# A change to a kernel

A Trainium2 kernel in raw Bass. Each change is traced through the code before it is run; then its result is given, and at the end why.

## The inputs

From the reference program:

~~~python
D_MODEL = 1024
BATCH = 1
SEQ = 1024
DEPTH = 1
PLE_DIM = 256
D_CONF = D_MODEL // 2
D_SC = D_MODEL // 2
N_GROUPS_CONF = 8
N_GROUPS_SC = 8
CONF_KERNEL = 31
SC_KERNEL = 3
FFN_KERNEL = 3
D_FF = 2816
EPS = 1e-6
W_IN_COLS = 2 * D_CONF + 3 * D_SC + 2 * D_MODEL
GRID_W = 64
CTX_LEN = 256
D_MIX = D_MODEL
D_ATTN = D_MIX // 2
D_POOL = D_MIX - D_ATTN
MLA_HEADS = 4
QK_NOPE_DIM = 128
QK_ROPE_DIM = 64
QK_HEAD_DIM = QK_NOPE_DIM + QK_ROPE_DIM
V_HEAD_DIM = D_ATTN // MLA_HEADS
Q_LORA_RANK = 256
KV_LORA_RANK = 128
ROPE_AXIS_DIM = QK_ROPE_DIM // 2
ROPE_BASE = 10000.0
POOL_WINDOWS = (2, 4, 8, 16)
POOL_GROUPS = len(POOL_WINDOWS)
POOL_GROUP_DIM = D_POOL // POOL_GROUPS
Q_BLOCK = 128
NORM_EPS = 1e-6
OFF_CQ = 0
OFF_CKV = OFF_CQ + Q_LORA_RANK
OFF_KR = OFF_CKV + KV_LORA_RANK
OFF_GA = OFF_KR + QK_ROPE_DIM
OFF_PIN = OFF_GA + D_ATTN
OFF_GP = OFF_PIN + D_POOL
D_IN_PROJ = OFF_GP + D_POOL
_drawn_inputs = setup_inputs
def setup_inputs(seed=0):
    out = dict(first_inputs(seed))
    for name, value in second_inputs(seed + 1).items():
        if name != "x":
            out[name + "_2"] = value
    return out
def setup_inputs(seed=0):
    import zlib
    import numpy as np
    out = dict(_drawn_inputs(seed))
    spreads = {}
    factors = {'b_gate': 8.0,
     'conv_a_b': 4.79,
     'ln_a_g': 3.21,
     'ln_a_b': 8.0,
     'conv_f_b': 6.214,
     'g_ple': 7.987,
     'ctx_2': 8.0,
     'c_ctx_2': 8.0,
     'b_mod_2': 5.488,
     'norm_g_2': 3.107,
     'q_lora_g_2': 8.0,
     'w_uq_2': 4.478,
     'kv_lora_g_2': 8.0,
     'q_norm_g_2': 8.0,
     'k_norm_g_2': 8.0,
     'pool_scale_2': 4.412}
    for name, (base, spread) in spreads.items():
        noise = np.random.default_rng([zlib.crc32(name.encode()), seed]).standard_normal(out[name].shape)
        drawn = base * np.exp(spread * noise) if base else spread * noise
        out[name] = __import__('jax').numpy.asarray(drawn.astype(out[name].dtype))
    for name, factor in factors.items():
        out[name] = (out[name] * factor).astype(out[name].dtype)
    return out
~~~

## The kernel

This version passes the check below. Parts that the changes do not touch are left out, as marked.

~~~python
import concourse.bass as bass
from concourse import mybir
from contextlib import ExitStack
F32 = mybir.dt.float32
F32R = mybir.dt.float32r
ALU = mybir.AluOpType
ACT = mybir.ActivationFunctionType
AX = mybir.AxisListType
P = 128
S = 1024
D = 1024
KD = D // P
H = 512
# ... lines 14 to 22 left out
CTX = 256
NKEY = S + CTX
KT = NKEY // P
HEADS, NOPE, ROPE, VD = 4, 128, 64, 128
QH = NOPE + ROPE
# ... lines 28 to 40 left out
COL = {}
# ... lines 42 to 129 left out
def build_program(nc, A, out, ydram, fdram, gdram, sdram):
    KB4 = 4096
    TB = 4160
    def at(name, shape, dtype, offset):
        return nc.alloc_sbuf_tensor_at(name, shape, dtype, offset=offset)
# ... lines 135 to 139 left out
    o_xbh = o_xal + 8 * KB4
# ... lines 141 to 144 left out
    o_t = o_c + 3648
# ... lines 146 to 152 left out
    XBh = at("xb_hi", [P, 8, S], F32R, o_xbh)
    XBl = at("xb_lo", [P, 8, S], F32R, o_xbl)
    R = at("resid", [P, 8, S], F32, o_r)
    ident = at("ident", [P, P], F32, o_c)
    ones = at("ones", [P, P], F32, o_c + 512)
    tab = at("tab", [P, 3 * P], F32, o_c + 1024)
    small = at("small", [P, 128], F32, o_c + 2560)
# ... lines 160 to 207 left out
    dgck = at("diag_ckv", [P, KT, P], F32, o_xah + 2 * KB4)
    CKh = at("ck_hi", [P, NKEY], F32R, o_r + 1024)
    CKl = at("ck_lo", [P, NKEY], F32R, o_r + 6144)
    CQh = at("cq_hi", [P, 2, S], F32R, o_r + 11264)
    CQl = at("cq_lo", [P, 2, S], F32R, o_r + 19456)
    krot = at("k_rot", [ROPE, NKEY], F32, o_r + 27648)
    ckvT = at("ckv_t", [P, NKEY], F32, o_t)
    krT = at("kr_t", [ROPE, NKEY], F32, o_t + 5120)
    sqkr = at("sq_kr", [ROPE, NKEY], F32, o_t + 10240)
    U3 = at("u3", [P, NKEY], F32, o_t + 15360)
# ... lines 218 to 220 left out
    inv = at("inv_cnt", [P, S], F32, o_t + 5120)
    pl = at("pooled", [P, S], F32, o_t)
    sgp = at("silu_gate_p", [P, S], F32, o_t + 9216)
    QNh = at("qn_hi", [P, S], F32R, o_xbh)
    QNl = at("qn_lo", [P, S], F32R, o_xbh + 4096)
    QRs = at("qr_hi_lo", [P, S], F32R, o_xbh + 8192)
    KNh = at("kn_hi", [P, NKEY], F32R, o_xbh + 12288)
    KNl = at("kn_lo", [P, NKEY], F32R, o_xbh + 17408)
    KRs = at("kr_hi_hi", [P, NKEY], F32R, o_xbh + 22528)
# ... lines 230 to 239 stand in the diff
    ybuf = at("y_back", [P, 8, S], F32, o_xbh)
    yout = at("out_t", [P, 2, S], F32, o_t)
    onat = at("out_nat", [P, 2, 8, P], F32, o_t + 2 * KB4)
    otr = at("out_token_raw", [P, 8, S], F32, o_r)
    otl = at("out_token_lo", [P, 8, S], F32R, o_r)
    oth = at("out_token_hi", [P, 8, S], F32R, o_xbl)
    oc = [at(f"out_copies_{k}", [P, 3, H], F32, o_ex + 3 * H * 4 * k) for k in range(2)]
    PS = nc.alloc_psum_tensor("ps", [P, 4096], F32)
    ST, SC, MODB = 2048, 3584, 3072
    conv_ps = PS[:, 6 * H:8 * H]
    sems = {}
    def sem(name):
        name = GOES_ON[name][0] if name in GOES_ON else name
        if name not in sems:
            sems[name] = nc.alloc_semaphore(name)
        return sems[name]
# ... lines 256 to 259 left out
    def f32(ap):
        return ap.bitcast(F32)
    def col(name, k, p=P):
# ... lines 263 to 366 left out
    def sync_program(sp):
# ... lines 368 to 378 left out
        L = Lin(SLABS["glu"])
# ... lines 380 to 382 left out
        sp.dma_start(gbc[:, :], A["g_mix"][0:1, :].to_broadcast([P, D])).then_inc(sem("consts_in"), 16)
# ... lines 384 to 560 left out
        L = Lin(SLABS["mla_in"])
# ... lines 562 to 566 left out
        L = Lin(SLABS["ga"])
# ... lines 568 to 574 left out
        L = Lin(SLABS["pin"])
# ... lines 576 to 584 left out
        def head_slab(h):
# ... lines 586 to 589 left out
            sp.dma_start(q2[:, :, 0:QH],
                         w_q[:, h * QH:(h + 1) * QH].rearrange("(k p) n -> p k n", p=P)).then_inc(sem(f"head_w{h % 2}"), 16)
# ... lines 592 to 606 left out
        L = Lin(SLABS["out"])
# ... lines 608 to 635 left out
    def pool_program(pool, n_slabs):
# ... lines 637 to 690 left out
        for begin, end, lag in ((SLABS["mix_b"] + 2, SLABS["ffn"] + 4, 0), (SLABS["ple"], SLABS["mla_in"], 0),
# ... lines 692 to 719 left out
            if begin == SLABS["out"] + 2:
# ... lines 721 to 727 left out
                for h in range(HEADS):
                    for t in range(8):
# ... lines 730 to 733 left out
                        if h == HEADS - 1 and t % 2 == 1:
                            j = 4 + t // 2
                            pool.wait_ge(sem("nope_pe"), 2 * HEADS)
# ... lines 737 to 750 left out
    def tensor_program(pe):
        mm = nc.tensor.matmul
        def split_products(dst, whk, wlk, rhk, rlk, first, last, begun=None):
# ... lines 754 to 763 left out
        def gemm(job, slab, rh, rl, kts, wcol, new_slab=True, n=1024, each_k=None, waited=KD, order=None,
                 col0=0, p=P, begins=1, weights=None, between=None, read=None):
            if job.n or job.c >= 2:
                pe.wait_ge(pair_free[job.slot], job.half())
            if new_slab:
                pe.wait_ge(split_done, slab.val(1))
            cuts = [(a, min(a + H, n)) for a in range(0, n, H)]
            order = order or range(kts)
            for n_k, k in enumerate(order):
                if between is not None:
                    between(n_k)
                if each_k is not None and k < waited:
                    pe.wait_ge(each_k[0], each_k[1] + (k + 1))
                if weights is None:
                    w = slice(wcol(k), wcol(k) + P)
                    wh, wl = whi[0:p, slab.slot, w], wlo[0:p, slab.slot, w]
                else:
                    wh, wl = (x[0:p, wcol(k)[0], wcol(k)[1]] for x in weights)
                last = split_products(
                    [pair(job, a, b) for a, b in cuts], wh, wl,
                    [rh[0:p, k, col0 + a:col0 + b] for a, b in cuts],
                    [rl[0:p, k, col0 + a:col0 + b] for a, b in cuts],
                    k == order[0], k == order[-1], begins if new_slab and k == order[0] else None)
                if read is not None and k == read[0]:
                    last.then_inc(read[1], 1)
            last.then_inc(job_done, 1)
        def warm(n, bank=6):
# ... lines 791 to 793 left out
        def w8(k):
# ... lines 795 to 953 left out
        for m in range(KD):
# ... lines 955 to 961 left out
            gemm(Lin(JOBS["wo"] + m), Lin(SLABS["wo"] + m), XAh, XAl, KD, w8, each_k=(sem("mx_lo"), 0) if m == 0 else None)
        def ffn_down(c, between=None):
# ... lines 964 to 969 left out
            for m in range(KD):
                if between is not None:
                    between(m)
                gemm(J + m, L + m // per, hi, lo, kts, lambda k: k * (P * per) + (m % per) * P, new_slab=m % per == 0,
                     between=first_lows if (c, m) == (1, 0) else None,
# ... lines 975 to 983 left out
        J, L = Lin(JOBS["ffn"]), Lin(SLABS["ffn"])
# ... lines 985 to 990 left out
        gemm(J, L, XBh, XBl, KD, w8, each_k=(sem("fx_lo"), 0), between=up_sums)
        gemm(J + 1, L + 1, XBh, XBl, KD, w8, between=up_scale)
        gemm(J + 2, L + 2, XBh, XBl, KD, w8)
        gemm(J + 3, L + 3, XBh, XBl, KD, w8, read=(3, sem("b12_read")))
# ... lines 995 to 1030 left out
        J, L = Lin(JOBS["down0"]), Lin(SLABS["down"])
# ... lines 1032 to 1052 left out
        J, L = Lin(JOBS["ple"]), Lin(SLABS["ple"])
        gemm(J, L, XBh, XBl, KD, w8, each_k=(sem("fx_lo"), 8), between=end_sums)
# ... lines 1055 to 1085 left out
        J, L = Lin(JOBS["mla_in"]), Lin(SLABS["mla_in"])
# ... lines 1087 to 1095 left out
        gemm(J, L, hch, hcl, KD, w8, n=CTX, begins=None, between=entry_steps)
        broadcast(Q1[:, :].rearrange("p (t n) -> p t n", n=P), 8, 4)
        gemm(J + 1, L + 1, hch, hcl, KD, w8, n=CTX, begins=None)
        def key_tile(u, k):
# ... lines 1100 to 1102 left out
            return split_products([pair(j, 0, H), pair(j, H, S)], whi[:, u, w], wlo[:, u, w],
                                  [XBh[:, k, 0:H], XBh[:, k, H:S]], [XBl[:, k, 0:H], XBl[:, k, H:S]],
# ... lines 1105 to 1111 left out
                key_tile(1, k - 1)
        key_tile(0, 7).then_inc(job_done, 1)
        for k in range(5, 8):
            last = key_tile(1, k)
        last.then_inc(job_done, 1)
# ... lines 1117 to 1127 stand in the diff
        def lora_scales(n):
            if n == 2:
                pe.wait_ge(sem("krot_mul"), 1)
                broadcast(dgck[:, :, :], KT, 6)
# ... lines 1132 to 1138 stand in the diff
        for a in (0, H):
            last = mm(PS[0:ROPE, ST + a:ST + a + H], rotm[:, :], krT[:, a:a + H], start=True, stop=True)
        last.then_inc(sem("rot_pe"), 1)
        gemm(j + 2, L + 2, XBh, XBl, KD, w8)
        gemm(j + 3, L + 3, XBh, XBl, KD, w8, between=lora_scales)
        J, L = Lin(JOBS["pin"]), Lin(SLABS["pin"])
        for gq in range(4):
            gemm(J + gq, L + gq, XBh, XBl, KD, w8, begins=3 if gq == 2 else 1)
        J, L = Lin(JOBS["pool"]), Lin(SLABS["pool"])
        for n, gq in enumerate(GROUPS):
            gemm(J + 2 * n, L + n, XBh, XBl, KD, w8)
            pe.wait_ge(sem("branch2_lo"), n + 1)
            gemm(J + (2 * n + 1), None, XAh[:, 4 + gq:5 + gq, :], XAl[:, 4 + gq:5 + gq, :], 1,
                 lambda k: (gq, slice(0, P)), new_slab=False, weights=(wpoolh, wpooll))
        def three(out, wh, wl, rh, rl, first=True, final=True):
            f = mm(out, wh, rh, start=first, stop=False)
            mm(out, wh, rl, start=False, stop=False)
            return f, mm(out, wl, rh, start=False, stop=final)
        def key_product(h, c):
            w = slice(0, NOPE)
            slot = Lin(SLABS["heads"] + h).slot
            k = slice(H * c, min(H * (c + 1), NKEY))
            first, last = three(PS[:, k], whi[:, slot, w], wlo[:, slot, w], CKh[:, k], CKl[:, k])
# ... lines 1162 to 1197 stand in the diff
            a, k0, k1 = PT_CHUNKS[j]
            pe.wait_ge(sem("p_scaled"), GOES_ON["p_scaled"][1] + 4 * g + 2 * a + (1 if k0 == 0 else 2))
            if 6 * g + j >= 2:
                pe.wait_ge(sem("pt_lo"), 6 * g + j - 1)
            for k in range(k0, k1):
                o = H * (5 + j % 2) + (k - k0) * P
                last = nc.tensor.transpose(PS[:, o:o + P], Pr[a][:, k * P:(k + 1) * P], ident[:, :])
            last.then_inc(sem("pt_pe"), 1)
        def scores(g, a, k0, k1, sums=None):
            q = slice(P * (2 * (g % 4) + a), P * (2 * (g % 4) + a + 1))
            o = PS[:, NKEY * a + k0:NKEY * a + k1]
            k = slice(k0, k1)
            mm(o, QNh[:, q], KNh[:, k], start=True, stop=False)
            if sums is not None:
                query_sum(sums)
            mm(o, QNh[:, q], KNl[:, k], start=False, stop=False)
            if sums is not None:
                query_sum(sums + 1)
            mm(o, QNl[:, q], KNh[:, k], start=False, stop=False)
            if sums is not None:
                query_sum(sums + 2)
# ... lines 1219 to 1222 left out
        def pv(g, at_col=SC):
            h = g // 4
            pe.wait_ge(sem("v_lo"), 5 * (h // 2 + 1))
            if g >= 1:
                pe.wait_ge(sem("o_read"), g)
            o = PS[:, at_col:at_col + 2 * P]
            v = slice(VD * (h % 2), VD * (h % 2 + 1))
            for k in range(KT):
                if k % 4 == 0:
                    pe.wait_ge(sem("pt_lo"), 6 * g + 4 + k // 4)
# ... lines 1233 to 1239 left out
        for h in range(HEADS):
# ... lines 1241 to 1243 left out
            if h:
                pe.wait_ge(sem("s_read"), 8 * h)
# ... lines 1246 to 1255 left out
            query_product(h, 0, NOPE, 3)
            if h:
                turn(before, 3)
            query_product(h, 1, NOPE, 3).then_inc(sem("rope_pe"), 1)
            if h:
                turn(before, 4)
                pe.wait_ge(sem("o_read"), before)
            for c in range(2):
                pe.wait_ge(sem("kn_sq"), GOES_ON["kn_sq"][1] + 3 * h + 1 + 2 * c)
# ... lines 1265 to 1276 stand in the diff
                wv = slice(5 * P, 7 * P)
# ... lines 1278 to 1283 stand in the diff
                        mm(o, CKh[:, keys], whi[:, L.slot, wv], start=True, stop=False)
                        mm(o, CKh[:, keys], wlo[:, L.slot, wv], start=False, stop=False)
                        last = mm(o, CKl[:, keys], whi[:, L.slot, wv], start=False, stop=True)
                    last.then_inc(sem("v_pe"), 1)
            g = 4 * h
            pe.wait_ge(sem("qr_f"), GOES_ON["qr_f"][1] + h + 1)
            pe.wait_ge(sem("qr_lo"), h + 1)
            pe.wait_ge(sem("kr_lo"), 2)
            pe.wait_ge(sem("kn_lo"), GOES_ON["kn_lo"][1] + 3 * h + 3)
            pe.wait_ge(sem("qn_lo"), GOES_ON["qn_lo"][1] + 2 * h + 2)
            if h % 2 == 0:
# ... lines 1295 to 1311 stand in the diff
            scores(g, 1, 768, 1280).then_inc(sem("s_done"), 1)
            for g in range(4 * h + 1, 4 * h + 4):
                pe.wait_ge(sem("s_read"), 2 * g - 1)
                scores(g, 0, 0, 512)
                if g > 4 * h + 1:
# ... lines 1317 to 1321 left out
                pe.wait_ge(sem("s_read"), 2 * g)
# ... lines 1323 to 1333 left out
        J, L = Lin(JOBS["out"]), Lin(SLABS["out"])
# ... lines 1335 to 1347 left out
        def out_product(q, k):
# ... lines 1349 to 1357 left out
            if (q, k) == (0, 1):
                pe.wait_ge(sem("pt_lo"), 6 * 4 * HEADS)
            if (q, k) == (0, 2):
                pe.wait_ge(sem("o_read"), 4 * HEADS)
# ... lines 1362 to 1378 left out
        pe.wait_ge(sem("s_read"), 8 * HEADS)
# ... lines 1380 to 1413 left out
    var, sd, rcp = small[:, 0:16], small[:, 16:32], small[:, 32:48]
    ssq, c_ss = small[:, 48:56], small[:, 56:58]
    Gx, Gc, gfn = small[:, 64:72], small[:, 72:80], small[:, 80:88]
    rql, rqs = small[:, 88:96], small[:, 96:104]
    eps_col = small[:, 64:65]
# ... lines 1419 to 1425 stand in the diff
            act.wait_ge(sem("var"), count)
            fn(sd[:, 0:n], var[:, 0:n], ACT.Sqrt).then_inc(sem("sd"), 1)
        act.dma_start(ident[:, :], A["ident"]).then_inc(sem("consts_in"), 16)
        act.dma_start(rotm[:, :], A["rotate"]).then_inc(sem("consts_in"), 16)
        act.wait_ge(sem("consts_set"), 2)
        fn(sd[:, 12:13], ones[:, 0:1], ACT.Sqrt)
        def x_square(t):
            act.wait_ge(*((sem("load_in0"), 16), (sem("load_in1"), 16), (sem("xn_in2"), 16), (sem("load_in0"), 32), (sem("load_in1"), 32))[t if t < 2 else t // 2 + 1])
            fn(sqj[t % 2][:, :], xn[:, t, :], ACT.Square, accum_out=ssq[:, t:t + 1]).then_inc(sem("n1_sq"), 1)
        def x_root(t):
            act.wait_ge(sem("row_var"), t + 1)
            fn(sd[:, t:t + 1], var[:, t:t + 1], ACT.Sqrt).then_inc(sem("row_sd"), 1)
# ... lines 1438 to 1455 left out
        for b, bin_ in enumerate(ROWS):
            r = 0
            for name, n in bin_:
                src = A[name]
                if name in ("q_norm_g_2", "k_norm_g_2"):
                    act.dma_start(rows[r:r + 1, b, :], src[0:1, 0:P]).then_inc(sem("rows_in"), 16)
                    act.dma_start(rows[r + 1:r + 2, b, 0:ROPE], src[0:1, P:QH]).then_inc(sem("rows_in"), 16)
# ... lines 1463 to 1476 left out
        def token_hi2(n, k0, c0, subs):
            act.wait_ge(sem("tok_dve"), subs)
            fn(XBh[:, k0:k0 + 4, c0:c0 + H], hraw[:, k0:k0 + 4, c0:c0 + H], ACT.Copy).then_inc(sem("tok_hi"), 1)
# ... lines 1480 to 1503 left out
        def win_activations(p):
# ... lines 1505 to 1508 left out
            elif kind == "cv":
                act.wait_ge(sem("pair_dve"), pair_dve(p))
                fn(T[2 + t % 2][:, 0:S], T[1][:, 0:S], ACT.Copy, scale=col("conv_b_w", t)).then_inc(sem("pair_act"), 1)
            elif kind == "gate":
                bias = [tab[:, COL["b_gate"] + t + j:COL["b_gate"] + t + j + 1] for j in range(2)]
                fn(pd[p % 2][:, 0:H], win_bank(p, 4), ACT.Sigmoid, bias=bias[1]).then_inc(sem("pair_act"), 1)
                act.wait_ge(sem("win_add"), 3 * p + 2)
                fn(pd[p % 2][:, H:S], pd[p % 2][:, H:S], ACT.Sigmoid, bias=bias[1]).then_inc(sem("pair_act"), 1)
                act.wait_ge(sem("win_add"), 3 * p + 3)
                fn(pc[p % 2][:, 0:S], pc[p % 2][:, 0:S], ACT.Sigmoid, bias=bias[0]).then_inc(sem("pair_act"), 1)
        def short_hi(c):
            k0, c0 = S_PLACE[c]
            act.wait_ge(sem("win_done"), WIN_AT[NWP - 1, (6, 5)[c]] + 1)
            fn(XBh[:, k0:k0 + 4, c0:c0 + H], gpad[:, :, H * c:H * (c + 1)], ACT.Copy).then_inc(sem("tok_hi"), 1)
# ... lines 1523 to 1571 left out
        for i in range(4):
# ... lines 1573 to 1575 left out
            fn(T[2 + i % 2][:, 0:S], conv[:, i, :], ACT.Square).then_inc(sem("ln_sq"), 1)
# ... lines 1577 to 1579 left out
        for i in range(4):
            act.wait_ge(sem("ln_n"), i + 1)
            fn(conv[:, i, :], conv[:, i, :], ACT.Silu, scale=col("ln_a_g", i), bias=col("ln_a_b", i)).then_inc(sem("a_silu"), 1)
            act.wait_ge(sem("a_silu"), i + 1)
            act.wait_ge(sem("win_done"), WIN_PRODUCTS)
            for c in range(2):
                k0, c0 = A_PLACE[c]
                fn(XBh[:, k0 + i, c0:c0 + H], conv[:, i, H * c:H * (c + 1)], ACT.Copy).then_inc(sem("branch_hi"), 1)
# ... lines 1588 to 1593 left out
        with act.Fori(0, KD // 2) as q:
            for u in range(2):
# ... lines 1596 to 1601 left out
                fn(tile(XBh, m), tile(R, m), ACT.Copy, scale=dcol("g_ffn", m)).then_inc(sem("fx_hi"), 1)
                settle(act)
                act.wait_ge(sem("ss_done"), q * 2 + (u + 1))
                fn(T[3][:, 0:S], tile(R, m), ACT.Square).then_inc(sem("fx_sq"), 1)
        def token_combs(ks):
            act.wait_ge(job_done, JOBS["ffn"])
            for k in ks:
                for to, u in ((2, 0), (1, 1)) if k < 4 else ((3, 0), (0, 1)):
                    fn(tcf[:, to, k % 4, :], R[:, k, H * u:H * (u + 1)], ACT.Copy, scale=col("g_ffn", k)).then_inc(sem("tc_act"), 1)
# ... lines 1611 to 1645 left out
        def comb_out(q, u, final=False):
# ... lines 1647 to 1662 left out
            fn(T[1][:, 0:S], T[0][:, 0:S], ACT.Identity, scale=dcol("conv_f_w", t), bias=dcol("conv_f_b", t)).then_inc(sem("fc_tap"), 1)
# ... lines 1664 to 1672 left out
        for c in range(NDC):
            if c >= 2:
                f_hi(c, range(4))
            if c == 0:
                for t in range(2):
# ... lines 1678 to 1682 left out
                    fn(rbc[:, :], cstage[:, t, :], ACT.Square, accum_out=c_ss[:, t:t + 1]).then_inc(sem("c_sq"), 1)
                act.wait_ge(sem("row_var"), 9)
                fn(sd[:, 8:10], var[:, 8:10], ACT.Sqrt).then_inc(sem("row_sd"), 1)
# ... lines 1686 to 1694 left out
        for m in range(KD):
            act.wait_ge(*free(Lin(JOBS["ffn_end"] + m)))
            fn(XBh[:, m, :], R[:, m, :], ACT.Copy, scale=col("g_ple", m)).then_inc(sem("fx_hi"), 1)
# ... lines 1698 to 1701 left out
            fn(T[1 + 2 * (m % 2)][:, 0:S] if m else rbc[:, :], R[:, m, :], ACT.Square).then_inc(sem("fx_sq"), 1)
# ... lines 1703 to 1709 left out
        for m in range(8):
            fn(ctxT[:, m, :], ctxT[:, m, :], ACT.Identity, scale=Gc[:, m:m + 1], bias=mod_sb[:, m, 1:2]).then_inc(sem("hc_f"), 1)
# ... lines 1712 to 1714 left out
        with act.Fori(0, KD - 1) as m:
# ... lines 1716 to 1720 left out
            fn(Q1[:, :], tile(R, m), ACT.Square).then_inc(sem("q12"), 1)
            fn(Q2[:, :], tile(R, m), ACT.Square, scale=dcol("g_final", m)).then_inc(sem("q12"), 1)
        for c in range(2):
# ... lines 1724 to 1729 left out
            fn(Q2[:, q], R[:, KD - 1, q], ACT.Square, scale=col("g_final", KD - 1)).then_inc(sem("q12"), 1)
        fn(T[1][ROPE:P, H + P:H + P + 1], ones[ROPE:P, 0:1], ACT.Sqrt)
        J = Lin(JOBS["mla_in"])
        def keys_out(j, a, b):
            act.wait_ge(job_done, j.val(1))
            fn(sqck[:, a:b], pair(j, 0, b - a), ACT.Square).then_inc(sem("lora_sq"), 1)
            fn(ckvT[:, a:b], pair(j, 0, b - a), ACT.Copy).then_inc(*one(free(j)))
        def rope_out(j, a, b):
            act.wait_ge(job_done, j.val(1))
            fn(sqkr[:, a:b], pair(j, 0, b - a, ROPE), ACT.Square).then_inc(sem("lora_sq"), 1)
            fn(krT[:, a:b], pair(j, 0, b - a, ROPE), ACT.Copy, scale=col("k_norm_g_2", 1, ROPE)).then_inc(*one(free(j)))
        root(16, 4)
        keys_out(J, S, NKEY)
        for m in range(8):
            if m == 2:
                rope_out(J + 1, S, NKEY)
            act.wait_ge(sem("h_n"), m + 1)
            fn(XBh[:, m, :], hT[:, m, :], ACT.Identity, bias=mod_sb[:, m, 0:1]).then_inc(sem("h_hi"), 1)
        keys_out(J + 2, 0, S)
        rope_out(J + 3, 0, S)
        for k in range(2):
            j = J + (4 + k)
# ... lines 1752 to 1757 stand in the diff
            fn(CQh[:, k, :], cqT[:, k, :], ACT.Copy, scale=col("q_lora_g_2", k)).then_inc(sem("cq_hi"), 1)
        for i in range(4):
            j = Lin(JOBS["ga"] + i)
            act.wait_ge(job_done, j.val(1))
            fn(ga[:, i, :], pair(j), ACT.Silu).then_inc(*one(free(j)))
            if i == 0:
                root(KT, 5)
# ... lines 1765 to 1776 left out
        for n, gq in enumerate(GROUPS):
# ... lines 1778 to 1783 left out
            act.dma_start(inv[:, :], A["inv_cnt"][gq:gq + 1, :].to_broadcast([P, S])).then_inc(sem("inv_in"), 16)
# ... lines 1785 to 1794 left out
        for v in range(2):
            fn(KRs[ROPE * v:ROPE * (v + 1), :], krot[:, :], ACT.Copy).then_inc(sem("kr_hi"), 1)
        def turned_hi(g, j):
            a, k0, k1 = ((0, 0, 4), (0, 4, 8), (0, 8, 10), (1, 0, 4), (1, 4, 8), (1, 8, 10))[j]
# ... lines 1799 to 1802 left out
            fn(PTh[:, k0:k1, P * a:P * (a + 1)], PS[:, o:o + (k1 - k0) * P].rearrange("p (t n) -> p t n", n=P),
               ACT.Copy).then_inc(sem("pt_hi_"), 1)
        def exponentials(g, a):
            t = 2 * (g % 4) + a
            act.wait_ge(sem("nbias"), 2 * g + a + 1)
            fn(Pr[a][:, :], Pr[a][:, :], ACT.Exp, scale=rqs[:, t:t + 1], bias=nbias[:, a:a + 1],
               accum_out=rsum4[:, t % 4:t % 4 + 1]).then_inc(sem("p_exp"), 1)
        for h in range(HEADS):
            before = 4 * h - 1
            for c in range(3):
                if h:
                    turned_hi(before, c)
                k = slice(H * c, min(H * (c + 1), NKEY))
                act.wait_ge(sem("kn_pe"), GOES_ON["kn_pe"][1] + 3 * h + c + 1)
                fn(KNh[:, k], PS[:, k], ACT.Copy, scale=col("k_norm_g_2", 0)).then_inc(sem("kn_hi"), 1)
# ... lines 1818 to 1824 stand in the diff
            fn(qwork[ROPE:P, :], PS[0:ROPE, 3 * H:5 * H], ACT.Square).then_inc(sem("qr_sq"), 1)
            if h:
                turned_hi(before, 4)
            act.wait_ge(sem("nope_pe"), 2 * h + 1)
            fn(QNh[:, 0:H], PS[:, 0:H], ACT.Copy, scale=col("q_norm_g_2", 0)).then_inc(sem("qn_hi"), 1)
            if h:
                turned_hi(before, 5)
            else:
                act.wait_ge(sem("kr_lo"), 1)
                fn(KRl[ROPE:P, :], f32(KRl[0:ROPE, :]), ACT.Copy).then_inc(sem("kr_lo"), 1)
                pool_high(7)
            act.wait_ge(sem("qn_lo"), GOES_ON["qn_lo"][1] + 2 * h + 1)
            fn(sqk[:, 0:H], PS[:, 0:H], ACT.Square).then_inc(sem("qn_sq"), 1)
            act.wait_ge(sem("nope_pe"), 2 * h + 2)
# ... lines 1839 to 1859 stand in the diff
                g = 4 * h + p
                if p:
                    for j in range(5):
                        turned_hi(g - 1, j)
# ... lines 1864 to 1869 left out
        act.wait_ge(sem("o_read"), 4 * HEADS)
# ... lines 1871 to 1925 left out
    def vector_program(dve):
        tt, ts, stt = nc.vector.tensor_tensor, nc.vector.tensor_scalar, nc.vector.scalar_tensor_tensor
        marks = [0]
        steps = [0]
        def link(ins):
            steps[0] += 1
            ins.then_inc(sem("chain"), 1)
            dve.wait_ge(sem("chain"), steps[0])
        def after_all(s, k):
            marks[0] += 1
            c = 58 + marks[0] % 6
            nc.vector.memset(small[:, c:c + 1], 0.0).then_inc(s, k)
        def rstd(n, width, cols, count, roots, dg=None, dcount=None, at_col=0, to=None, src=None):
            dve.wait_ge(sem("cols_pe"), cols)
            ts(var[:, 0:n], PS[:, SC + at_col:SC + at_col + n] if src is None else src, 1.0 / width, EPS, ALU.mult, ALU.add).then_inc(sem("var"), 1)
            dve.wait_ge(sem("sd"), count)
# ... lines 1942 to 1949 left out
        nc.vector.memset(ones[:, :], 1.0).then_inc(sem("consts_set"), 1)
# ... lines 1951 to 1953 left out
        def x_rcp(t):
            dve.wait_ge(sem("row_sd"), t + 1)
            nc.vector.reciprocal(rcp[:, t:t + 1], sd[:, t:t + 1]).then_inc(sem("chain"), 1)
# ... lines 1957 to 1960 left out
        for t in range(9):
            if t < 8:
# ... lines 1963 to 1965 left out
                stt(xs[:, t % 2, :], xn[:, t, :], rcp[:, t:t + 1], gbc[:, :], ALU.mult, ALU.mult).then_inc(sem("xs_ready"), 1)
# ... lines 1967 to 1979 left out
        def taps_of(a, b):
            for n in range(a, b):
# ... lines 1982 to 1987 left out
                if k == 0:
                    ts(conv_ps, source, col("conv_a_w", i), col("conv_a_b", i), ALU.mult, ALU.add).then_inc(sem("conv_tap"), 1)
# ... lines 1990 to 1992 left out
        def read_mod(g):
            dve.wait_ge(sem("mod_pe"), g + 1)
            n = 2 if g < 4 else 1
            bias = tab[:, COL["b_mod_2"] + 4 * g:COL["b_mod_2"] + 4 * g + 4]
            tt(mod_sb[:, 4 * g:4 * g + 4, 0:n], PS[:, SC + 64:SC + 72].rearrange("p (t n) -> p t n", n=2)[:, :, 0:n],
               bias.unsqueeze(2).to_broadcast([P, 4, n]), ALU.add).then_inc(sem("mod_read"), 1)
# ... lines 1999 to 2077 left out
        nc.vector.tensor_copy(tab[:, :], PS[:, SC:SC + 3 * P]).then_inc(sem("tab_ready"), 1)
# ... lines 2079 to 2183 left out
        def residual_tail(m, hi, lo, sq, gname, mval, sbase):
            dve.wait_ge(sem(hi), mval)
            stt(tile(XBl, m), tile(R, m), dcol(gname, m), f32(tile(XBh, m)), ALU.mult, ALU.subtract).then_inc(sem(lo), 1)
# ... lines 2187 to 2337 left out
        for c in range(NDC - 1):
            if c == 1:
# ... lines 2340 to 2343 left out
                for t in range(2):
                    ts(cstage[:, t, :], cstage[:, t, :], rcp[:, 8 + t:9 + t], None, ALU.mult).then_inc(sem("cs_ready"), 1)
# ... lines 2346 to 2362 left out
        for m in range(KD + 1):
# ... lines 2364 to 2367 left out
            def low(k):
                dve.wait_ge(sem("fx_hi"), 9 + k)
                stt(XBl[:, k, :], R[:, k, :], col("g_ple", k), f32(XBh[:, k, :]), ALU.mult, ALU.subtract).then_inc(sem("fx_lo"), 1)
# ... lines 2371 to 2434 left out
        link(nc.vector.tensor_copy(tot, PS[:, SC:SC + 16].rearrange("p (s t) -> p s t", s=2)))
        ts(var[:, 0:8], tot[:, 0, :], 1.0 / D, EPS, ALU.mult, ALU.add).then_inc(sem("chain"), 1)
        steps[0] += 1
        link(ts(tot[:, 1, :], tot[:, 1, :], 1.0 / D, EPS * EPS, ALU.mult, ALU.add))
        stt(var[:, 8:16], tot[:, 0, :], EPS / D, tot[:, 1, :], ALU.mult, ALU.add).then_inc(sem("var"), 1)
        dve.wait_ge(sem("sd"), 4)
        link(nc.vector.reciprocal(rcp[:, 0:16], sd[:, 0:16]))
        diagonals(Q1[:, :].rearrange("p (t n) -> p t n", n=P), 8, rh)
        dve.wait_ge(sem("bc_pe"), 4)
        for m in range(9):
            if m < 8:
                stt(hT[:, m, :], R[:, m, :], Gx[:, m:m + 1], PS[:, ST:ST + S], ALU.mult, ALU.mult).then_inc(sem("h_n"), 1)
            if m >= 1:
                dve.wait_ge(sem("h_hi"), m)
                dve.wait_ge(sem("h_n"), m)
                stt(XBl[:, m - 1, :], hT[:, m - 1, :], mod_sb[:, m - 1, 0:1], f32(XBh[:, m - 1, :]),
                    ALU.add, ALU.subtract).then_inc(sem("h_lo"), 1)
        diagonals(Q2[:, :].rearrange("p (t n) -> p t n", n=P), 8, rf)
        dve.wait_ge(sem("lora_sq"), 6)
        tt(cqs[:, 0, :], cqs[:, 0, :], cqs[:, 1, :], ALU.add).then_inc(sem("s12_done"), 1)
        dve.wait_ge(sem("bc_pe"), 5)
# ... lines 2456 to 2462 stand in the diff
        for k in range(2):
            dve.wait_ge(sem("cq_hi"), k + 1)
            stt(CQl[:, k, :], cqT[:, k, :], col("q_lora_g_2", k), f32(CQh[:, k, :]), ALU.mult, ALU.subtract).then_inc(sem("cq_lo"), 1)
        dve.wait_ge(*free(J + 3))
        dve.wait_ge(sem("rope_in"), 32)
        dve.wait_ge(sem("rot_pe"), 1)
        tt(U3[0:ROPE, 0:S], PS[0:ROPE, ST:ST + S], sinb[:, :], ALU.mult).then_inc(sem("krot_mul"), 1)
        tt(krot[:, 0:S], krT[:, 0:S], cosb[:, :], ALU.mult).then_inc(sem("krot_done"), 1)
        nc.vector.tensor_copy(krot[:, S:NKEY], krT[:, S:NKEY]).then_inc(sem("krot_done"), 1)
        dve.wait_ge(sem("krot_mul"), 1)
        dve.wait_ge(sem("krot_done"), 2)
        tt(krot[:, 0:S], krot[:, 0:S], U3[0:ROPE, 0:S], ALU.add).then_inc(sem("krot_done"), 1)
        dve.wait_ge(sem("bc_pe"), 6)
        stt(ckvT[:, :], ckvT[:, :], col("kv_lora_g_2", 0), PS[:, ST:ST + NKEY], ALU.mult, ALU.mult).then_inc(sem("ck_f"), 1)
# ... lines 2477 to 2482 left out
        for at_n, gq in enumerate(GROUPS):
# ... lines 2484 to 2510 left out
        for at_n, gq in enumerate(GROUPS):
# ... lines 2512 to 2515 left out
            stt(pl[:, :], pair(J + 1), col("pool_scale_2", gq), sgp[:, :], ALU.mult, ALU.mult).then_inc(sem("pool_ready"), 1)
# ... lines 2517 to 2519 left out
        nc.vector.memset(eps_col, EPS).then_inc(sem("chain"), 1)
        steps[0] += 1
        def turned_lo(g, j):
            a, k0, k1 = ((0, 0, 4), (0, 4, 8), (0, 8, 10), (1, 0, 4), (1, 4, 8), (1, 8, 10))[j]
# ... lines 2524 to 2526 left out
            tt(PTl[:, k0:k1, cols], PS[:, o:o + (k1 - k0) * P].rearrange("p (t n) -> p t n", n=P),
               f32(PTh[:, k0:k1, cols]), ALU.subtract).then_inc(sem("pt_lo"), 1)
        def maxima(g, a):
# ... lines 2530 to 2533 left out
            nc.vector.tensor_tensor_reduce(out=Pr[a][:, :], in0=PS[:, NKEY * a:NKEY * (a + 1)], in1=rkbc[:, :], scale=1.0,
                                           scalar=-3.0e38, op0=ALU.mult, op1=ALU.max,
                                           accum_out=mx[:, a:a + 1]).then_inc(sem("s_read"), 1)
            dve.wait_ge(sem("s_read"), 2 * g + a + 1)
            stt(nbias[:, a:a + 1], mx[:, a:a + 1], -1.0, rqs[:, t:t + 1], ALU.mult, ALU.mult).then_inc(sem("nbias"), 1)
        def inverse(g, a):
            t = 2 * (g % 4) + a
            dve.wait_ge(sem("p_exp"), 2 * g + a + 1)
            nc.vector.reciprocal(rsum4[:, t % 4:t % 4 + 1], rsum4[:, t % 4:t % 4 + 1]).then_inc(sem("rs"), 1)
        def gated(g):
# ... lines 2544 to 2547 left out
            tt(part, PS[:, o:o + 2 * P].rearrange("p (t q) -> p t q", t=2), part, ALU.mult).then_inc(sem("o_read"), 1)
        for h in range(HEADS):
            before = 4 * h - 1
            def key_lo(c):
                k = slice(H * c, min(H * (c + 1), NKEY))
                dve.wait_ge(sem("kn_hi"), GOES_ON["kn_hi"][1] + 3 * h + c + 1)
                stt(KNl[:, k], PS[:, k], col("k_norm_g_2", 0), f32(KNh[:, k]), ALU.mult, ALU.subtract).then_inc(sem("kn_lo"), 1)
            def query_fold(c):
                q = slice(H * c, H * (c + 1))
                dve.wait_ge(sem("qn_sq"), 2 * h + c + 1)
                tt(sqk[ROPE:P, q], sqk[ROPE:P, q], qwork[ROPE:P, q], ALU.add).then_inc(sem("q_fold"), 1)
            def query_lo(c):
                q = slice(H * c, H * (c + 1))
                dve.wait_ge(sem("qn_hi"), 2 * h + c + 1)
                stt(QNl[:, q], PS[:, q], col("q_norm_g_2", 0), f32(QNh[:, q]), ALU.mult, ALU.subtract).then_inc(sem("qn_lo"), 1)
# ... lines 2563 to 2573 left out
            if h == 0:
                dve.wait_ge(sem("rope_in"), 48)
                link(ts(csq[:, :], csq[:, :], col("q_norm_g_2", 1), None, ALU.mult))
                dve.wait_ge(sem("kr_hi"), 2)
                tt(KRl[0:ROPE, :], krot[:, :], f32(KRs[0:ROPE, :]), ALU.subtract).then_inc(sem("kr_lo"), 1)
            dve.wait_ge(sem("qr_sq"), GOES_ON["qr_sq"][1] + h + 1)
            tt(qwork[0:ROPE, :], PS[ROPE:P, 3 * H:5 * H], csq[ROPE:P, :], ALU.mult).then_inc(sem("chain"), 1)
            if h:
                turned_lo(before, 4)
            tt(PS[0:ROPE, 3 * H:5 * H], PS[0:ROPE, 3 * H:5 * H], csq[0:ROPE, :], ALU.mult).then_inc(sem("chain"), 1)
            steps[0] += 2
            query_lo(0)
            dve.wait_ge(sem("chain"), steps[0])
            tt(qwork[0:ROPE, :], PS[0:ROPE, 3 * H:5 * H], qwork[0:ROPE, :], ALU.add).then_inc(sem("qr_f"), 1)
            if h:
# ... lines 2589 to 2602 stand in the diff
                for i in range(KT // 2):
                    dve.wait_ge(sem("v_hi"), 5 * (h // 2) + i + 1)
                    tt(Vl[:, 2 * i:2 * i + 2, :], PS[:, H * (2 + i):H * (3 + i)].rearrange("p (t n) -> p t n", t=2),
                       f32(Vh[:, 2 * i:2 * i + 2, :]), ALU.subtract).then_inc(sem("v_lo"), 1)
            query_fold(1)
            dve.wait_ge(sem("qsum_pe"), h + 1)
            tt(tmp8, PS[:, SC + 272:SC + 280], rql, ALU.mult).then_inc(sem("qf"), 1)
            dve.wait_ge(sem("qf"), h * 4 + 1)
            tt(tmp8, tmp8, rql, ALU.mult).then_inc(sem("qf"), 1)
            dve.wait_ge(sem("qf"), h * 4 + 2)
            ts(var[:, 0:8], tmp8, 1.0 / QH, EPS, ALU.mult, ALU.add).then_inc(sem("head_var"), 1)
            dve.wait_ge(sem("head_sd"), h + 1)
            nc.vector.reciprocal(tmp8, sd[:, 0:8]).then_inc(sem("qf"), 1)
# ... lines 2616 to 2622 stand in the diff
                    inverse(g - 1, 1)
                    for j in range(3):
                        turned_lo(g - 1, j)
                maxima(g, 0)
                if p:
# ... lines 2628 to 2684 left out
        dve.wait_ge(sem("o_read"), 4 * HEADS)
# ... lines 2686 to 2777 left out
~~~

## The check

Each version is built for the chip and then run in the instruction-level simulator with its race detector on. The run must end, and the outputs must be finite and agree with the reference within bounds. A version can fail by a data race, a semaphore race, a deadlock, NaN or inf, wrong values, a read of memory that it has not written, or a refusal by the build. The simulator fills memory that was never written with NaN and refuses most reads of bytes that still belong to an earlier tile.

## Change 1, to the kernel above

~~~diff
--- before.py
+++ after.py
@@ -230,10 +230,12 @@
     KRl = at("kr_lo_lo", [P, NKEY], F32R, o_xbh + 27648)
     Vh = at("v_hi", [P, KT, 2 * VD], F32R, o_xbh + 32768)
     Vl = at("v_lo", [P, KT, 2 * VD], F32R, o_xbh + 43008)
-    sqk = at("sq_head", [P, NKEY], F32, o_xbh + 53248)
+    sqk = at("sq_head", [P, S], F32, o_xbh + 53248)
     qwork = at("q_rope_work", [P, S], F32, o_xbh + 58368)
     csq = at("cos_sin_q", [P, S], F32, o_xbh + 62464)
     PTh = at("pt_hi", [P, KT, 2 * P], F32R, o_xah)
+    KSQ = at("k_rope_squares", [P, NKEY], F32R, o_t + 20480)
+    onesr = at("ones_r", [P, P], F32R, o_t + 25600)
     rkbc = at("k_scale_bc", [P, NKEY], F32, o_xah + KT * 2 * P * 4)
     PTl = at("pt_lo", [P, KT, 2 * P], F32R, o_t)
     Pr = [at(f"prob{k}", [P, NKEY], F32, o_t + KT * 2 * P * 4 + 5120 * k) for k in range(2)]
@@ -1117,11 +1119,6 @@
         gemm(J + 4, L + 2, XBh, XBl, KD, w8)
         broadcast(Q2[:, :].rearrange("p (t n) -> p t n", n=P), 8, 5)
         gemm(J + 5, L + 3, XBh, XBl, KD, w8)
-        def key_sums(n):
-            if n == 4:
-                pe.wait_ge(sem("lora_sq"), 4)
-                for t in range(KT):
-                    mm(PS[:, SC + 32 + t:SC + 33 + t], sqkr[:, t * P:(t + 1) * P], ones[0:ROPE, 0:1], start=True, stop=True)
         def lora_sums(n):
             if n == 2:
                 column_sums(sqck, KT, 0, sem("lora_sq"), 3)
@@ -1132,7 +1129,7 @@
             if n == 5:
                 column_sums(cqs[:, 0, :], 8, 16, sem("s12_done"), 23)
         j, L = Lin(JOBS["ga"]), Lin(SLABS["ga"])
-        gemm(j, L, XBh, XBl, KD, w8, between=key_sums)
+        gemm(j, L, XBh, XBl, KD, w8)
         gemm(j + 1, L + 1, XBh, XBl, KD, w8, between=lora_sums)
         pe.wait_ge(*free(J + 3))
         pe.wait_ge(sem("y_ready"), 8)
@@ -1162,36 +1159,30 @@
             if c == 0:
                 first.then_inc(slab_begun, 1)
             return last
-        def key_sum(t):
-            return mm(PS[:, SC + 256 + t:SC + 257 + t], sqk[:, t * P:(t + 1) * P], ones[:, 0:1], start=True, stop=True)
+        def key_sums(h):
+            if h == 0:
+                pe.wait_ge(sem("ksq_ready"), 2)
+            else:
+                pe.wait_ge(sem("pt_lo"), 6 * 4 * h)
+            for a, b in ((S, NKEY), (0, H), (H, S)):
+                o = PS[:, 5 * H + a:5 * H + b]
+                mm(o, onesr[:, :], KSQ[:, a:b], start=True, stop=False)
+                last = mm(o, ones[:, :], rkbc[:, a:b], start=False, stop=True)
+                if a != 0:
+                    last.then_inc(sem("ksum_pe"), 1)
         def query_sum(t):
             last = mm(PS[:, SC + 272 + t:SC + 273 + t], sqk[:, t * P:(t + 1) * P], ones[:, 0:1], start=True, stop=True)
             if t == 7:
                 last.then_inc(sem("qsum_pe"), 1)
-        def key_scales(h, j):
-            k0, k1 = ((0, 4), (4, 8), (8, 10))[j]
-            if j == 2:
-                pe.wait_ge(sem("kbc_read"), 3 * h + 1)
-            for k in range(k0, k1):
-                o = H * (5 + j % 2) + (k - k0) * P
-                last = mm(PS[:, o:o + P], rcp[:, k:k + 1].to_broadcast([P, P]), ident[:, :], start=True, stop=True)
-            last.then_inc(sem("kbc"), 1)
-        def query_product(h, c, col, at_bank, sums=None):
+        def query_product(h, c, col, at_bank):
             slot = Lin(SLABS["heads"] + h).slot
             q = slice(H * c, H * (c + 1))
             for k in range(2):
                 w = slice(NOPE + 2 * P * k + col, NOPE + 2 * P * k + col + P)
                 o = PS[:, H * (at_bank + c):H * (at_bank + c + 1)]
                 mm(o, whi[:, slot, w], CQh[:, k, q], start=k == 0, stop=False)
-                if sums is not None:
-                    key_sum(sums + 2 * k)
                 mm(o, whi[:, slot, w], CQl[:, k, q], start=False, stop=False)
-                if sums is not None:
-                    key_sum(sums + 2 * k + 1)
                 last = mm(o, wlo[:, slot, w], CQh[:, k, q], start=False, stop=k == 1)
-            if sums == 4:
-                key_sum(8)
-                key_sum(9).then_inc(sem("ksum_pe"), 1)
             return last
         PT_CHUNKS = ((0, 0, 4), (0, 4, 8), (0, 8, 10), (1, 0, 4), (1, 4, 8), (1, 8, 10))
         def turn(g, j):
@@ -1265,12 +1256,13 @@
                 pe.wait_ge(sem("kn_lo"), GOES_ON["kn_lo"][1] + 3 * h + 1 + c)
                 if c == 1 and h:
                     turn(before, 5)
-                query_product(h, c, 0, 0, 4 * c).then_inc(sem("nope_pe"), 1)
+                query_product(h, c, 0, 0).then_inc(sem("nope_pe"), 1)
             if h:
                 pe.wait_ge(sem("qr_f"), GOES_ON["qr_f"][1] + h + 1)
                 pv(before, 4 * H)
             if h == 0:
                 warm(2)
+            key_sums(h)
             if h % 2 == 0:
                 pe.wait_ge(sem("kn_lo"), GOES_ON["kn_lo"][1] + 3 * h + 3)
                 pe.wait_ge(sem("qr_f"), GOES_ON["qr_f"][1] + h + 1)
@@ -1278,6 +1270,8 @@
                 for i in range(KT // 2):
                     if i == 2 and h:
                         pe.wait_ge(sem("o_read"), 4 * h)
+                    if i == 3:
+                        pe.wait_ge(sem("k_log"), 2 * h + 2)
                     for k in (2 * i, 2 * i + 1):
                         keys = slice(k * P, (k + 1) * P)
                         o = PS[:, H * (2 + i) + 2 * P * (k % 2):H * (2 + i) + 2 * P * (k % 2 + 1)]
@@ -1295,17 +1289,9 @@
                 pe.wait_ge(sem("v_lo"), 5 * (h // 2) + 3)
             scores(g, 0, 1024, 1280)
             scores(g, 1, 0, 256)
-            pe.wait_ge(sem("k_rcp"), h + 1)
-            if h % 2 == 0:
-                pe.wait_ge(sem("v_lo"), 5 * (h // 2 + 1))
-            if h:
-                pe.wait_ge(sem("pt_lo"), 6 * g)
-                pe.wait_ge(sem("o_read"), g)
-            key_scales(h, 0)
             pe.wait_ge(sem("q_fold"), GOES_ON["q_fold"][1] + 2 * h + 1)
+            pe.wait_ge(sem("k_log"), 2 * h + 1)
             scores(g, 0, 0, 512, 0)
-            key_scales(h, 1)
-            key_scales(h, 2)
             pe.wait_ge(sem("q_fold"), GOES_ON["q_fold"][1] + 2 * h + 2)
             scores(g, 0, 512, 1024, 4).then_inc(sem("s_done"), 1)
             scores(g, 1, 256, 768)
@@ -1419,7 +1405,7 @@
     mx, nbias = small[:, 104:106], small[:, 108:110]
     tmp8, tmp8b = small[:, 110:118], small[:, 118:126]
     tot = small[:, 110:126].rearrange("p (s t) -> p s t", s=2)
-    rsum4, krc, kvar, ksd = small[:, 10:14], small[:, 48:58], small[:, 66:76], small[:, 76:86]
+    rsum4 = small[:, 10:14]
     def scalar_program(act):
         fn = nc.scalar.activation
         def root(n, count):
@@ -1752,6 +1738,8 @@
             act.wait_ge(job_done, j.val(1))
             fn(cqs[:, k, :], pair(j), ACT.Square).then_inc(sem("lora_sq"), 1)
             fn(cqT[:, k, :], pair(j), ACT.Copy).then_inc(*one(free(j)))
+        act.wait_ge(sem("lora_sq"), 4)
+        fn(KSQ[0:ROPE, :], sqkr[:, :], ACT.Copy).then_inc(sem("ksq_hi"), 1)
         act.wait_ge(sem("y_out"), GOES_ON["y_out"][1] + 8 * 16)
         for k in range(2):
             act.wait_ge(*free(J + (4 + k)))
@@ -1818,7 +1806,7 @@
             for c in range(3):
                 k = slice(H * c, min(H * (c + 1), NKEY))
                 act.wait_ge(sem("kn_lo"), GOES_ON["kn_lo"][1] + 3 * h + c + 1)
-                fn(sqk[:, k], PS[:, k], ACT.Square).then_inc(sem("kn_sq"), 1)
+                fn(rkbc[:, k], PS[:, k], ACT.Square).then_inc(sem("kn_sq"), 1)
             if h:
                 turned_hi(before, 3)
             act.wait_ge(sem("rope_pe"), h + 1)
@@ -1839,21 +1827,25 @@
             fn(QNh[:, H:S], PS[:, H:S], ACT.Copy, scale=col("q_norm_g_2", 0)).then_inc(sem("qn_hi"), 1)
             act.wait_ge(sem("qr_f"), GOES_ON["qr_f"][1] + h + 1)
             fn(QRs[0:ROPE, :], qwork[0:ROPE, :], ACT.Copy).then_inc(sem("qr_hi"), 1)
-            act.wait_ge(sem("k_var"), h + 1)
-            fn(ksd, kvar, ACT.Sqrt, scale=1.0 / QH, bias=eps_col).then_inc(sem("k_sd"), 1)
             act.wait_ge(sem("qn_lo"), GOES_ON["qn_lo"][1] + 2 * h + 2)
             fn(sqk[:, H:S], PS[:, H:S], ACT.Square).then_inc(sem("qn_sq"), 1)
+            def value_hi(i):
+                act.wait_ge(sem("v_pe"), 5 * (h // 2) + i + 1)
+                fn(Vh[:, 2 * i:2 * i + 2, :], PS[:, H * (2 + i):H * (3 + i)].rearrange("p (t n) -> p t n", t=2),
+                   ACT.Copy).then_inc(sem("v_hi"), 1)
+            fn(sd[:, 12:13], ones[:, 0:1], ACT.Ln)
+            for n, (a, b) in enumerate(((S, NKEY), (0, S))):
+                act.wait_ge(sem("ksum_pe"), 2 * h + n + 1)
+                fn(rkbc[:, a:b], PS[:, 5 * H + a:5 * H + b], ACT.Ln, scale=1.0 / QH, bias=eps_col).then_inc(sem("k_log"), 1)
             if h % 2 == 0:
-                for i in range(KT // 2):
-                    act.wait_ge(sem("v_pe"), 5 * (h // 2) + i + 1)
-                    fn(Vh[:, 2 * i:2 * i + 2, :], PS[:, H * (2 + i):H * (3 + i)].rearrange("p (t n) -> p t n", t=2),
-                       ACT.Copy).then_inc(sem("v_hi"), 1)
-            for j, (k0, k1) in enumerate(((0, 4), (4, 8), (8, 10))):
-                act.wait_ge(sem("kbc"), 3 * h + j + 1)
-                if h and j == 0:
-                    act.wait_ge(sem("s_read"), 8 * h)
-                o = H * (5 + j % 2)
-                fn(rkbc[:, k0 * P:k1 * P], PS[:, o:o + (k1 - k0) * P], ACT.Copy).then_inc(sem("kbc_read"), 1)
+                for i in range(3):
+                    value_hi(i)
+            act.wait_ge(sem("k_log"), 2 * h + 2)
+            fn(rkbc[:, :], rkbc[:, :], ACT.Exp, scale=-0.5).then_inc(sem("k_scale"), 1)
+            if h % 2 == 0:
+                for i in range(3, 5):
+                    value_hi(i)
+            fn(sd[:, 12:13], ones[:, 0:1], ACT.Sqrt)
             act.wait_ge(sem("head_var"), h + 1)
             fn(sd[:, 0:8], var[:, 0:8], ACT.Sqrt).then_inc(sem("head_sd"), 1)
             for p in range(4):
@@ -2456,7 +2448,9 @@
         for m in range(8):
             stt(R[:, m, :], R[:, m, :], col("g_final", m), PS[:, ST:ST + S], ALU.mult, ALU.mult).then_inc(sem("y_ready"), 1)
         dve.wait_ge(sem("cols_pe"), 5)
-        link(nc.vector.tensor_copy(krc, PS[:, SC + 32:SC + 32 + KT]))
+        nc.vector.tensor_copy(onesr[:, :], ones[:, :]).then_inc(sem("ksq_ready"), 1)
+        dve.wait_ge(sem("ksq_hi"), 1)
+        tt(KSQ[ROPE:P, :], sqkr[:, :], f32(KSQ[0:ROPE, :]), ALU.subtract).then_inc(sem("ksq_ready"), 1)
         rstd(KT, 128, 5, 5, 4, dgck[:, :, :])
         J = Lin(JOBS["mla_in"])
         dve.wait_ge(sem("y_out"), GOES_ON["y_out"][1] + 8 * 16)
@@ -2589,14 +2583,10 @@
                 turned_lo(before, 5)
             else:
                 pool_low(3)
-            dve.wait_ge(sem("ksum_pe"), h + 1)
-            tt(kvar, PS[:, SC + 256:SC + 256 + KT], krc, ALU.add).then_inc(sem("k_var"), 1)
             query_lo(1)
             dve.wait_ge(sem("qr_hi"), GOES_ON["qr_hi"][1] + h + 1)
             tt(QRs[ROPE:P, :], qwork[0:ROPE, :], f32(QRs[0:ROPE, :]), ALU.subtract).then_inc(sem("qr_lo"), 1)
             query_fold(0)
-            dve.wait_ge(sem("k_sd"), h + 1)
-            nc.vector.reciprocal(rcp[:, 0:KT], ksd).then_inc(sem("k_rcp"), 1)
             if h:
                 gated(before)
             if h % 2 == 0:
@@ -2616,7 +2606,7 @@
             dve.wait_ge(sem("qf"), h * 4 + 3)
             stt(rqs, tmp8, SCALE, rql, ALU.mult, ALU.mult).then_inc(sem("qf"), 1)
             dve.wait_ge(sem("qf"), h * 4 + 4)
-            dve.wait_ge(sem("kbc_read"), 3 * h + 3)
+            dve.wait_ge(sem("k_scale"), h + 1)
             for p in range(4):
                 g = 4 * h + p
                 if p:
~~~

### Trace

1. The hunks in order.
 - Allocations: `sqk` shrinks to [P, S]. `KSQ` is added at o_t+20480 (5120 bytes) and `onesr` at o_t+25600 (512 bytes).
 - PE, ga: the early rope column sums into SC+32 are removed.
 - PE helpers: `key_sum` and `key_scales` go. `key_sums(h)` writes banks 7, 5 and 6 and increments `ksum_pe`. `query_product` loses `sums`.
 - PE head: `key_sums(h)` is called after `pv`. V block i=3 waits on `k_log`.
 - PE scores: the waits on `k_rcp`, full `v_lo`, `pt_lo` and `o_read` go, and a `k_log` wait is added.
 - Names: `krc`, `kvar` and `ksd` are removed.
 - ACT: `KSQ` high is written. Key squares go into `rkbc`. Ln and Exp replace the root and the broadcast copies, and V high is split 3+2.
 - DVE: `onesr` and `KSQ` low are written. The key variance and reciprocal go, and the maxima wait on `k_scale`.

2. Space for `sqk`. It starts at 53248 and now ends at 57344, below `qwork` at 58368. Remaining users touch columns 0:1024 only: the squares on `0:H` and `H:S`, the folds, and `query_sum(t)` for t up to 7. The range is enough.

3. Do `KSQ` and `onesr` overlap something live? U3 ends at o_t+20480, and `Pr` ends at 10240+2·5120=20480. The `sgp`, `inv`, `pl`, `krT` and `sqkr` tiles all lie below. Lines 160-207 and 218-220, which place other tiles, are left out. No printed placement at an `o_t` offset overlaps the new bytes, so this remains an unseen risk.

4. Who writes the new operands? ACT waits `lora_sq` 4. The increments run keys, rope, keys, rope, so both parts of `sqkr` are complete. ACT writes `KSQ[0:ROPE, :]`, and DVE waits `ksq_hi` 1. It then writes `KSQ[ROPE:P, :]` from two inputs that both start at partition 0. The two DVE writes raise `ksq_ready` to 2, and PE waits for 2 at h=0. All 128 partitions of both operands are written. `sqkr` is overwritten by `sgp` later, while ACT's `root(KT, 5)` comes after the DVE read through `var`.

5. Can the `ksq_hi` wait close a cycle? ACT reaches its copy after jobs J+4 and J+5, which PE issues before ga. DVE has already passed `cols_pe` 5, which comes later in PE's stream. No cycle appears.

6. Values in `key_sums`. `onesr` × `KSQ` sums hi plus lo over 64+64 partitions. `ones` × `rkbc` adds 128 nope squares. Every output partition holds the complete sum, as a broadcast requires. Ln with scale 1/192 and bias eps, then Exp with scale -0.5, gives 1/sqrt(mean+eps). That matches the removed root and reciprocal. The Trainium skill (ScalarE activation LUTs) measures exp at up to 165 ULP in [1,2), about 2e-5 relative, which is small.

7. PSUM placement. a=1024 gives 3584:3840 in bank 7; a=0 gives bank 5; a=512 gives bank 6. Each range fits one bank. Each pair opens with start=True and is closed before the next group. The query sums at SC+272 share bank 7, but each is a complete group of its own. The Trainium skill (PSUM) says clearing affects bits, not data, so no finished sum is lost.

8. Are those banks free? For h=1, PE waits `pt_lo` 24, so all six chunks of g=3 have been read. Bank 7 held the output of g=2; `pv(3, 4*H)` already waits `o_read` 3. For h=0, the earlier bank 4-6 broadcast was read by DVE before its first `kn_lo`. That has been waited on. The banks are free.

9. `rkbc` lifetime. ACT now writes it at the head's start, and the removed `s_read` 8h wait used to guard it. PE waits `s_read` 8h, then issues key products; ACT waits `kn_pe`. For h=1 that means `s_read` 8. Left-out lines 1246-1255 hold the product itself, but it overwrites the score banks which that wait guards. At h=0, `dgck` reaches o_xah+13312 over part of `rkbc`. Its PE broadcast precedes the key products, so it is dead.

10. `rkbc` within a head. PE waits `kn_sq` 3h+3 before the second query product, hence before `key_sums`. `ksum_pe` rises only for a=1024 and a=512: 1,2 at h=0; 3,4 at h=1; 7,8 at h=3. ACT waits 2h+1 and 2h+2. The first Ln overwrites S:NKEY after its matmul, and the second overwrites 0:S after both others. Exp waits `k_log` 2h+2, and DVE waits `k_scale` h+1 before maxima. Every stage is ordered.

11. Is `eps_col` complete when Ln reads it? DVE's memset counts in `chain`. The wait on `chain` before `qr_f` covers it, and ACT waits `qr_f` before the Ln. Its column 64 is untouched in the printed head code.

12. V block, even h. PE fills banks 2, 3 and 4, then waits `k_log` 2h+2 before bank 5. ACT raises that count before `value_hi(0)`, so no cycle exists. Bank 6 follows the same wait. The `v_hi` count remains 5.

13. Removed PE waits, odd h: does anything cover bank 4, where `pv(before, 4 * H)` landed? `scores(g, 1, 768, 1280)` writes 2048:2560, exactly bank 4, and the `o_read` 4h wait in the V block is skipped. DVE issues `query_fold(0)`, `gated(before)`, then `query_fold(1)`. PE waits `q_fold` for 2h+2 before these scores. The Trainium skill (VectorE) describes the engine queue as strict FIFO, with a start-to-start gap until the pipe empties, so the gated PSUM read precedes that increment. Scores into banks 2 and 3 follow the `kn_sq` and `qr_f` waits. Covered.

14. Removed waits, even h. First scores touch banks 0-4 only, and `v_lo` +3 covers banks 2-4. Turns into banks 5 and 6 need `p_scaled` of this head, which follows maxima, themselves after all V lows on DVE. Query sums in bank 7 follow `k_log` 2h+1, so ACT's Ln read there is finished.

15. Dummy activations write `sd[:, 12:13]`, column 28, outside `sd[:, 0:8]` and outside `rsum4` at 10:14. The removed `link` dropped its increment and its step together.

16. Balance. No printed line gives a fault. The riskiest access is the odd-head score into bank 4, closed by `q_fold` 2h+2. The residual risks are the unseen tiles around o_t+20480 and early `rkbc` bytes. The forecast is a pass.

Verdict before the run: it passes the check (chance of passing: 75 in 100).

### Result

The version passed the check. It also gave the right result on a Trainium2 chip.

## Why change 1 passed

A near version failed with a data race:

~~~text
PsumBankConflict: PSUM bank conflict (core 0): Activation READ(ps) and the earlier PE WRITE(ps) both use PSUM bank 7, partitions 0-31, and nothing orders them: the earlier instruction is PE instruction #7287 and engine Activation is only synchronized with PE instructions through #7271.
Prior Instruction I-10655 :  PE Matmult out=[dt.float32@ps_set+3858:[[4096, 128], [1, 1]]] in=[dt.float32@ones_58_set:[[128, 128], [1, 1]], dt.float32@sq_head_140_set+256:[[1024, 128], [1, 128]]] start_tensor_calc=True stop_tensor_calc=True tile_size=(128, 128) tile_position=(0, 0) 
[cut]
~~~

From that version to this one:

~~~diff
--- before.py
+++ after.py
@@ -1165,10 +1165,10 @@
             else:
                 pe.wait_ge(sem("pt_lo"), 6 * 4 * h)
-            for a in range(0, NKEY, H):
-                b = min(a + H, NKEY)
+            for a, b in ((S, NKEY), (0, H), (H, S)):
                 o = PS[:, 5 * H + a:5 * H + b]
                 mm(o, onesr[:, :], KSQ[:, a:b], start=True, stop=False)
                 last = mm(o, ones[:, :], rkbc[:, a:b], start=False, stop=True)
-            last.then_inc(sem("ksum_pe"), 1)
+                if a != 0:
+                    last.then_inc(sem("ksum_pe"), 1)
         def query_sum(t):
             last = mm(PS[:, SC + 272 + t:SC + 273 + t], sqk[:, t * P:(t + 1) * P], ones[:, 0:1], start=True, stop=True)
@@ -1272,5 +1272,5 @@
                         pe.wait_ge(sem("o_read"), 4 * h)
                     if i == 3:
-                        pe.wait_ge(sem("k_log"), h + 1)
+                        pe.wait_ge(sem("k_log"), 2 * h + 2)
                     for k in (2 * i, 2 * i + 1):
                         keys = slice(k * P, (k + 1) * P)
@@ -1291,4 +1291,5 @@
             scores(g, 1, 0, 256)
             pe.wait_ge(sem("q_fold"), GOES_ON["q_fold"][1] + 2 * h + 1)
+            pe.wait_ge(sem("k_log"), 2 * h + 1)
             scores(g, 0, 0, 512, 0)
             pe.wait_ge(sem("q_fold"), GOES_ON["q_fold"][1] + 2 * h + 2)
@@ -1834,10 +1835,11 @@
                    ACT.Copy).then_inc(sem("v_hi"), 1)
             fn(sd[:, 12:13], ones[:, 0:1], ACT.Ln)
-            act.wait_ge(sem("ksum_pe"), h + 1)
-            fn(rkbc[:, :], PS[:, 5 * H:5 * H + NKEY], ACT.Ln, scale=1.0 / QH, bias=eps_col).then_inc(sem("k_log"), 1)
+            for n, (a, b) in enumerate(((S, NKEY), (0, S))):
+                act.wait_ge(sem("ksum_pe"), 2 * h + n + 1)
+                fn(rkbc[:, a:b], PS[:, 5 * H + a:5 * H + b], ACT.Ln, scale=1.0 / QH, bias=eps_col).then_inc(sem("k_log"), 1)
             if h % 2 == 0:
                 for i in range(3):
                     value_hi(i)
-            act.wait_ge(sem("k_log"), h + 1)
+            act.wait_ge(sem("k_log"), 2 * h + 2)
             fn(rkbc[:, :], rkbc[:, :], ACT.Exp, scale=-0.5).then_inc(sem("k_scale"), 1)
             if h % 2 == 0:
~~~

The easiest place to break is PSUM bank 7. `key_sums(h)` puts the last 256 key sums at columns 3584 to 3839, and `query_sum(t)` writes the same bank at `SC + 272 + t`. ScalarE's Ln reads the key sums, so the query sums must not start before that read ends.

The near version had no `k_log` wait before `scores(g, 0, 0, 512, 0)`. Its message names an Activation read and a PE write of one column at 3858, which is `SC + 272 + 2`. The operand `sq_head` at +256 is `t` = 2, so the writer is `query_sum(2)`. The reader is likely the single Ln over `PS[:, 5 * H:5 * H + NKEY]`.

At even heads the wait at `i == 3` of the V block already followed that Ln. Odd heads skip the block, so the pair is likely from an odd head.

This version splits the Ln and reads `S` to `NKEY` first. It raises `k_log` to 2h+1, and PE executes `pe.wait_ge(sem("k_log"), 2 * h + 1)` before its first query sum, at every head. Banks 5 and 6 are read by the second Ln. V block `i == 3` waits for 2h+2, and the turns follow `k_scale` through the maxima.

The message supplies the rule that the two accesses must be ordered. The Trainium skill's PSUM page gives the same rule per bank and quadrant, whatever the columns.

The trace in hindsight. The forecast was right. Step 14 names the deciding order, "Query sums in bank 7 follow `k_log` 2h+1", but under even heads. There the V block's wait for 2h+2 comes first anyway. Step 13, on odd heads, treats banks 2 to 4 and leaves bank 7 out, though the quoted wait is unconditional.

Step 13 is false in "The Trainium skill (VectorE) describes the engine queue as strict FIFO": the PSUM and TensorE pages say that, while the VectorE page gives the pipeline gap.

Steps 3, 8 and 9 rest partly on left-out lines. The pass settles, for the simulator, their doubts about tiles near `o_t + 20480` and early `rkbc` bytes. The chip run gave the right result.

To carry over. When a new ScalarE read of PSUM shares a bank with small PE outputs at other columns, look for the wait before the PE write in both odd and even heads, since a wait inside `if h % 2 == 0` covers only half of them.
